# A change to a kernel

A Trainium2 kernel in Tile. Each change is traced through the code before it is run; then its result is given, and at the end why.

## The inputs

From the reference program:

~~~python
D_MODEL = 1024
BATCH = 1
SEQ = 256
DEPTH = 2
CHUNK = 64
Q_BLOCK = 128
EPS = 1e-6
ROPE_THETA = 10000.0
A_HEADS = D_MODEL // 128
A_DK = 64
A_DV = 64
B_HEADS = D_MODEL // 128
B_DH = 64
C_DH = 64
C_DV = 2 * C_DH
C_HEADS = D_MODEL // C_DV
N_GROUPS = 4
EXPERTS_PER_GROUP = 8
TOP_K_IN_GROUP = 2
D_EXPERT = D_MODEL // 2
N_EVEN = (DEPTH + 1) // 2
N_ODD = DEPTH // 2
_EVEN_COLS = (A_HEADS * A_DK, A_HEADS * A_DK, A_HEADS * A_DV, A_HEADS * A_DV,
              B_HEADS * B_DH, B_HEADS * B_DH, B_HEADS * B_DH, B_HEADS)
EVEN_IN = sum(_EVEN_COLS)
EVEN_SPLITS = tuple(int(c) for c in np.cumsum(_EVEN_COLS)[:-1])
EVEN_OUT = A_HEADS * A_DV + B_HEADS * B_DH
ODD_IN = C_HEADS * (2 * C_DH + 2 * C_DH + C_DV)
ODD_OUT = C_HEADS * C_DV
kernel_name = 'hybrid_hgrn2_fox_diffattn_hmoe'
~~~

The reference program's inputs, by name, type and shape:

~~~text
x: float32 [1, 256, 1024]
positions: int32 [1, 256]
hgrn_lb_logits: float32 [2, 512]
norm_mix: float32 [2, 1024]
norm_ffn: float32 [2, 1024]
even_w_in: float32 [1, 1024, 3592]
even_w_out: float32 [1, 1024, 1024]
fox_f_bias: float32 [1, 8]
hgrn_out_norm: float32 [1, 64]
fox_q_norm: float32 [1, 64]
fox_k_norm: float32 [1, 64]
odd_w_in: float32 [1, 1024, 3072]
odd_w_out: float32 [1, 1024, 1024]
diff_q_norm: float32 [1, 64]
diff_k_norm: float32 [1, 64]
diff_lambda_q1: float32 [1, 64]
diff_lambda_k1: float32 [1, 64]
diff_lambda_q2: float32 [1, 64]
diff_lambda_k2: float32 [1, 64]
diff_subln: float32 [1, 128]
moe_router_group: float32 [2, 1024, 4]
moe_router_expert: float32 [2, 4, 1024, 8]
moe_w_gate: float32 [2, 4, 8, 1024, 512]
moe_w_up: float32 [2, 4, 8, 1024, 512]
moe_w_down: float32 [2, 4, 8, 512, 1024]
~~~

## The kernel

This version passes the check below. Parts that the changes do not touch are left out, as marked.

~~~python
import math
from contextlib import ExitStack
import concourse.bass as bass
import concourse.tile as tile
from concourse import mybir
from concourse._compat import with_exitstack
F32 = mybir.dt.float32
F32R = mybir.dt.float32r
I32 = mybir.dt.int32
U32 = mybir.dt.uint32
AF = mybir.ActivationFunctionType
ALU = mybir.AluOpType
AX = mybir.AxisListType
PSUM = bass.MemoryType.PSUM
P = 128
D = 1024
S = 256
NT = S // P
KD = D // P
FE = 512
NE = 32
CAP = 32
NEXTRA = 2 * S // CAP
EPS = 1e-6
NEG = -1e30
LAMBDA_INIT = 0.8 - 0.6 * math.exp(-0.3)
SLOTS = 22
SPLIT = (5, 6)
# ... lines 29 to 31 left out
C_TRI, C_CM, C_LVL, C_SEL, C_IOTA, C_INV = 134, 262, 390, 582, 646, 902
C_E, C_G, C_PAD, C_SUM, C_N = 934, 966, 998, 1038, 1070
V_GM, V_GR, V_GF, V_LB, V_HG, V_SUB, V_LAM, V_FB = 0, 16, 32, 48, 56, 57, 58, 62
V_FQ, V_FK, V_DQ, V_DK, V_N = 70, 71, 72, 136, 200
def _pi2():
    out, rest = [6.28125], 2.0 * math.pi - 6.28125
    for q in (2.0 ** -17, 2.0 ** -27):
        out.append(math.floor(rest / q) * q)
        rest -= out[-1]
    return out + [rest]
PI2 = _pi2()
class Slots:
    def __init__(self, nc, pool, chunks, n, reserve):
        self.nc, self.pool, self.chunks, self.n = nc, pool, chunks, n
        self.live, self.reserve = 0, reserve
        self.issued, self.taken = [], 0
    def tile(self, dt=F32):
        return self.pool.tile([P, 2048], dt, name="w", tag="w", bufs=self.n)
    def alloc(self, dt=F32):
        assert self.reserve > 0
        self.reserve -= 1
        self.live += 1
        return self.tile(dt)
    def hold(self):
        t = self.alloc()
        self.nc.gpsimd.memset(t[:, 0:1], 0.0)
        return t
    def halves(self):
        t = self.hold()
        return t[:, 0:1024], t[:, 1024:2048]
    def free(self, n=1, keep=0):
        self.live -= n
        self.reserve += keep
        self.pump()
    def pump(self, most=1000):
        while most > 0 and self.live + self.reserve < self.n and len(self.issued) < len(self.chunks):
            src, k = self.chunks[len(self.issued)]
            w = self.tile().rearrange("p (k f) -> p k f", k=k)
            self.nc.sync.dma_start(out=w, in_=src)
            self.issued.append(w)
            self.live += 1
            most -= 1
    def take(self):
        self.taken += 1
        return self.issued[self.taken - 1]
class Banks:
    def __init__(self, a, b):
        self.t = (a, b)
    def __getitem__(self, i):
        return self.t[i[1]][i[0], i[2]]
@with_exitstack
def hybrid_kernel(ctx: ExitStack, tc: tile.TileContext, x, pos, vec, wr, wbf, const,
                  w_in0, w_out0, w_in1, w_out1, w_gate, w_up, w_down, out):
    nc = tc.nc
    V, A, G, T = nc.vector, nc.scalar, nc.gpsimd, nc.tensor
    cst = ctx.enter_context(tc.tile_pool(name="cst", bufs=1))
    ring = ctx.enter_context(tc.tile_pool(name="ring", bufs=SLOTS))
    sc = ctx.enter_context(tc.tile_pool(name="sc", bufs=2))
    ps = ctx.enter_context(tc.tile_pool(name="ps", bufs=2, space=PSUM))
    n_small = [0]
    def s2(shape):
        return sc.tile(shape, F32, name="s2", tag="s2", bufs=5)
    def sm(shape, dt=F32):
        n_small[0] += 1
        few = math.prod(shape[1:]) <= 8
        return sc.tile(shape, dt, name=f"sm{n_small[0]}", tag="few" if few else "sm", bufs=16 if few else 7)
    def pa(shape):
        return ps.tile(shape, F32, name="pa", tag="pa", bufs=4)
    def pb(shape):
        return ps.tile(shape, F32, name="pb", tag="pb", bufs=2)
    def pc():
        return Banks(*[ps.tile([P, 512], F32, name="pc", tag="pc", bufs=2) for _ in range(2)])
    h = cst.tile([P, NT, D], F32, name="h")
    ct = cst.tile([P, C_N], F32, name="ct")
    vt = cst.tile([P, V_N], F32, name="vt")
    posi = cst.tile([P, NT], I32, name="posi")
    wrt = cst.tile([P, KD, 40], F32, name="wrt")
    own = cst.tile([P, 512], F32, name="own")
# ... lines 110 to 112 left out
    RA = cst.tile([P, NT, NE], F32, name="RA")
    CW = cst.tile([P, NT, NE], F32, name="CW")
    tab = cst.tile([1, 2 * NEXTRA + 1], I32, name="tab")
    wbh = cst.tile([P, 2, KD, 8], F32R, name="wbh")
    rsm = cst.tile([P, NT], F32, name="rsm")
# ... lines 118 to 130 left out
    def cols(w, j):
        v = w.rearrange("(k p) f -> p k f", p=P)
        return [(v[:, 4 * a:4 * a + 4, 512 * j:512 * j + 512], 4) for a in range(2)]
    def cols_T(w, j):
        v = w.rearrange("(k p) f -> p k f", p=P)
        return [(v[:, :, 512 * j + 256 * a:512 * j + 256 * a + 256], 8) for a in range(2)]
    def rows(w, j):
        v = w.rearrange("(k p) c -> p k c", p=P)
        return [(v[:, 2 * j:2 * j + 2, :], 2)]
# ... lines 140 to 142 left out
    def experts(l):
        r = []
        for e in range(NE):
            i = l * NE + e
            r += [(v[i][:, 4 * a:4 * a + 4, :], 4) for v in (gate_v, up_v) for a in range(2)]
            r += [(down_v[i][:, :, 512 * a:512 * a + 512], 4) for a in range(2)]
        return r
# ... lines 150 to 161 left out
    R = Slots(nc, ring, chunks, SLOTS, RES0)
# ... lines 163 to 166 left out
    nc.sync.dma_start(out=posi, in_=pos)
    def router(l):
        nc.sync.dma_start(out=wrt, in_=wr[:, l])
        G.tensor_tensor(out=wrt, in0=wrt, in1=vt[:, V_GR + 8 * l:V_GR + 8 * l + 8].unsqueeze(2).broadcast_to([P, KD, 40]),
                        op=ALU.mult)
    router(0)
    R.pump()
    def rstd_of(dst, ssq, n):
        A.activation(out=dst, in_=ssq, func=AF.Ln, scale=1.0 / n, bias=eps)
        return A.activation(out=dst, in_=dst, func=AF.Exp, scale=-0.5)
# ... lines 177 to 190 left out
    def norm_factors():
        for t in range(NT):
            ss = sm([P, 2])
            for n in range(2):
                c = slice(512 * n, 512 * n + 512)
                junk = s2([P, 512])
                A.activation(out=junk, in_=h[:, t, c], func=AF.Square, accum_out=ss[:, n:n + 1])
            rs = rsm[:, t:t + 1]
            V.tensor_tensor(out=rs, in0=ss[:, 0:1], in1=ss[:, 1:2], op=ALU.add)
            rstd_of(rs, rs, D)
    def mm3(out, lhsT, rhs, start, stop):
        T.matmul(out=out, lhsT=lhsT[0], rhs=rhs[0], start=start, stop=False)
        T.matmul(out=out, lhsT=lhsT[0], rhs=rhs[1], start=False, stop=False)
        return T.matmul(out=out, lhsT=lhsT[1], rhs=rhs[0], start=False, stop=stop)
    class Weights:
        def __init__(self, n, slots):
            self.n, self.free = n, slots
            self.ready, self.rest = [], []
            self.ahead()
        def ahead(self):
            while self.n > 0 and self.free > 0:
                self.n -= 1
                self.free -= 1
# ... lines 214 to 227 left out
        def next(self):
            self.ahead()
            return self.ready.pop(0)
        def done(self):
            self.free += 1
            R.free(1, keep=1 if self.n > 0 else 0)
    def proj_tok(uT, W):
        pts = [pa([P, 512]) for _ in range(NT)]
        def part(t, k, w):
            W.last = mm3(pts[t], uT(k, t * P, (t + 1) * P), [x[:, k % 2, :] for x in w], k == 0, k == KD - 1)
# ... lines 238 to 244 left out
        for t in range(NT):
            for k in range(4, 8):
                part(t, k, w[k // 2 - 2])
                if t == 1 and k % 2 == 1:
                    W.done()
        return pts
    def proj_T(uT, W):
        pt = pa([P, 2, S])
        for m in range(2):
            hi, lo = W.next()
            for k in range(KD):
                mm3(pt[:, m, :], (hi[:, k, :], lo[:, k, :]), uT(k), k == 0, k == KD - 1)
            W.done()
        return pt
    def keep_busy(n):
        pt = pb([P, 512])
        for _ in range(n):
            last = T.matmul(out=pt, lhsT=ident, rhs=ct[:, 0:512], start=True, stop=True)
        return last
    def head_norm(pt, t):
        pv = pt.rearrange("p (n d) -> p n d", d=64)
        sq = s2([P, 8, 64])
        A.activation(out=sq, in_=pv, func=AF.Square, scale=rsm[:, t:t + 1])
        ss = sm([P, 8])
        V.tensor_reduce(out=ss, in_=sq, axis=AX.X, op=ALU.add)
        rs = sm([P, 8])
        rstd_of(rs, ss, 64)
        V.tensor_scalar(out=rs, in0=rs, scalar1=rsm[:, t:t + 1], scalar2=None, op0=ALU.mult)
        qn = s2([P, 8, 64])
        V.tensor_tensor(out=qn, in0=pv, in1=rs.unsqueeze(2).broadcast_to([P, 8, 64]), op=ALU.mult)
        return qn
    def transpose_heads(qn, dst, t, gain=None):
        pt = pb([P, 4, P])
        q2 = qn.rearrange("p n d -> p (n d)")
        for m in range(4):
            T.transpose(out=pt[:, m, :], in_=q2[:, m * P:(m + 1) * P], identity=ident)
        if gain is None:
            A.copy(out=dst[:, :, t * P:(t + 1) * P], in_=pt)
        else:
            A.mul(out=dst[:, :, t * P:(t + 1) * P], in_=pt, mul=gain)
    def scores(qT, kT, m, L, bias0, bias1):
        pt = pc()
        for q, k, o in ((slice(0, P), slice(0, P), slice(0, P)), (slice(P, S), slice(0, S), slice(P, P + S))):
            for hp in range(2):
                r = slice(64 * hp, 64 * hp + 64)
                T.matmul(out=pt[:, hp, o], lhsT=qT[r, m, q], rhs=kT[r, m, k], start=True, stop=True, tile_position=(64 * hp, 0))
        mx = sm([P, 4])
        for hp in range(2):
# ... lines 293 to 298 left out
        V.tensor_scalar(out=nm, in0=mx, scalar1=-1.0, scalar2=None, op0=ALU.mult)
# ... lines 300 to 307 left out
        V.reciprocal(out=rc, in_=sums)
        return rc
    def p_transposed(probs, PT):
        pt = pc()
        for i, pr in enumerate(probs):
            for b in range(3):
                T.transpose(out=pt[:, i, b * P:(b + 1) * P], in_=pr[:, b * P:(b + 1) * P], identity=ident)
        A.copy(out=PT[:, 0, :], in_=pt[:, 0, 0:384])
        V.tensor_copy(out=PT[:, 1, :], in_=pt[:, 1, 0:384])
    def apply_probs(ot, v0, v1, p0, p1):
        n = range(len(ot))
        for i in n:
            T.matmul(out=ot[i][:, 0:P], lhsT=v0[i], rhs=p0[i][:, 0:P], start=True, stop=True)
        for i in n:
            T.matmul(out=ot[i][:, P:S], lhsT=v0[i], rhs=p0[i][:, P:S], start=True, stop=False)
        for i in n:
            T.matmul(out=ot[i][:, P:S], lhsT=v1[i], rhs=p1[i], start=False, stop=True)
    def maps():
        x = [R.hold() for _ in range(3)]
        PT = [w[:, 768 * i:768 * i + 768].rearrange("p (n c) -> p n c", n=2) for w in x[0:2] for i in range(2)]
        Ls = [[x[2][:, 384 * (2 * i + j):384 * (2 * i + j) + 384] for j in range(2)] for i in range(2)]
        Ls.append([w[:, 1536:1920] for w in x[0:2]])
        return PT, Ls
    class OutProj:
        def __init__(self, W):
            self.acc = [pc(), Banks(pa([P, 512]), pa([P, 512]))]
            self.W = W
        def mm(self, t, n, k, start, stop):
            o, w = self.o
            return mm3(self.acc[t][:, n, :], [a[:, k, t * P:(t + 1) * P] for a in o],
                       [a[:, 0, 512 * n:512 * n + 512] for a in w], start, stop)
        def block(self, o, k, start):
            self.o = o, self.W.next()
            for t in range(NT):
                for n in range(2):
                    self.mm(t, n, k, start, False)
            self.W.done()
        def first(self, o):
            for k in range(4):
                self.block(o, k, k == 0)
            R.free(1)
        def second(self, o):
            for k in range(2):
                self.block(o, k, False)
            self.w = [(o, self.W.next()) for _ in range(2)]
        def finish(self, t, n):
            for k in range(2):
                self.o = self.w[k]
                m = self.mm(t, n, 2 + k, False, k == 1)
            c = slice(512 * n, 512 * n + 512)
            V.tensor_tensor(out=h[:, t, c], in0=h[:, t, c], in1=self.acc[t][:, n, :], op=ALU.add)
            return m
        def done(self):
            for _ in range(2):
                self.W.done()
            R.free(1)
    def even():
        v4 = lambda a: a.rearrange("p (m t) -> p m t", m=4)
        uT, ia, iv = transposed(vt[:, V_GM:V_GM + 8])
        W = Weights(36, SPLIT[0])
        with tc.issue_after(ia.ins):
            norm_factors()
        pr = pb([P, S])
        for t in range(NT):
            T.matmul(out=pr[:, t * P:(t + 1) * P], lhsT=rsm[:, t:t + 1].broadcast_to([P, P]), rhs=ident, start=True,
                     stop=True)
        A.copy(out=RB, in_=pr)
# ... lines 375 to 378 left out
        e2 = sm([P, 2, 4])
        with tc.issue_after(ia.ins), tc.issue_after(iv.ins):
            lbl = vt[:, V_LB:V_LB + 8].rearrange("p (r m) -> p r m", r=2)
            V.tensor_tensor(out=m_, in0=lbl[:, 0, :], in1=lbl[:, 1, :], op=ALU.max)
# ... lines 383 to 415 left out
        for m2 in range(2):
# ... lines 417 to 420 left out
            V.tensor_tensor(out=Aq[:, c, :], in0=q[:, c, :], in1=f[:, c, :], op=ALU.mult)
        with tc.issue_after(last.ins):
            A.preload_act_table_set(SET6)
        pf = pb([8, S])
# ... lines 425 to 429 left out
        V.tensor_tensor(out=z, in0=pf, in1=RB[0:8], op=ALU.mult)
        V.tensor_scalar(out=z, in0=z, scalar1=vt[0:8, V_FB:V_FB + 1], scalar2=None, op0=ALU.add)
        V.scalar_tensor_tensor(out=az, in0=z, scalar=-1.0, in1=z, op0=ALU.mult, op1=ALU.min)
        A.activation(out=az, in_=az, func=AF.Exp)
        A.activation(out=az, in_=az, func=AF.Ln, bias=one[0:8])
        V.scalar_tensor_tensor(out=z, in0=z, scalar=0.0, in1=az, op0=ALU.min, op1=ALU.subtract)
        V.tensor_tensor_scan(out=ncum, data0=one[0:8].broadcast_to([8, S]), data1=z, initial=0.0, op0=ALU.mult,
                             op1=ALU.subtract)
        Tcur = [f_]
        Toff = [0]
        def diag_level(i, rhs):
            pt = pc()
            for m in range(4):
                for t in range(NT):
                    for b in range(4):
                        c = slice(t * P + 32 * b, t * P + 32 * b + 32)
                        for hp in range(2):
                            r = slice(64 * hp, 64 * hp + 64)
                            T.matmul(out=pt[32 * b:32 * b + 32, hp, (2 * m + t) * 32:(2 * m + t) * 32 + 32],
                                     lhsT=B[r, m, c], rhs=rhs[r, m, c], start=True, stop=True,
                                     tile_position=(64 * hp, 32 * b))
            mask = ct[:, C_LVL + 32 * i:C_LVL + 32 * i + 32].bitcast(I32)
            for hp in range(2):
                V.copy_predicated(out=D32[:, hp, :, :], mask=mask.unsqueeze(1).broadcast_to([P, 8, 32]),
                                  data=pt[:, hp, 0:256].rearrange("p (x t) -> p x t", t=32))
        def double(hh):
            x_ = 1024 // (2 * hh)
            av = Aq_.rearrange("p (x two r) -> p x two r", two=2, r=hh)
            bv = B_.rearrange("p (x two r) -> p x two r", two=2, r=hh)
            tv = Tcur[0].rearrange("p (x two) -> p x two", two=2)
            V.tensor_tensor(out=av[:, :, 1, :], in0=av[:, :, 1, :], in1=tv[:, :, 0:1].broadcast_to([P, x_, hh]),
                            op=ALU.mult)
            V.tensor_tensor(out=bv[:, :, 0, :], in0=bv[:, :, 0, :], in1=tv[:, :, 1:2].broadcast_to([P, x_, hh]),
                            op=ALU.mult)
            nt = Ts[:, Toff[0]:Toff[0] + x_]
            Toff[0] += x_
            V.tensor_tensor(out=nt, in0=tv[:, :, 0], in1=tv[:, :, 1], op=ALU.mult)
            Tcur[0] = nt
        def level32():
            pt = pc()
            for m in range(4):
                for t in range(NT):
                    for c2 in range(2):
                        c = t * P + 64 * c2
                        for hp in range(2):
                            r = slice(64 * hp, 64 * hp + 64)
                            T.matmul(out=pt[64 * c2:64 * c2 + 32, hp, (2 * m + t) * 32:(2 * m + t) * 32 + 32],
                                     lhsT=B[r, m, c:c + 32], rhs=Aq[r, m, c + 32:c + 64], start=True, stop=True,
                                     tile_position=(64 * hp, 64 * c2))
            for hp in range(2):
                for c2 in range(2):
# ... lines 481 to 484 left out
        def level64():
            pt = pc()
            for m in range(4):
                for t in range(NT):
                    c = t * P
                    for hp in range(2):
                        r = slice(64 * hp, 64 * hp + 64)
                        T.matmul(out=pt[0:64, hp, (2 * m + t) * 64:(2 * m + t) * 64 + 64],
                                 lhsT=B[r, m, c:c + 64], rhs=Aq[r, m, c + 64:c + P], start=True, stop=True,
                                 tile_position=(64 * hp, 0))
            for hp in range(2):
                src = pt[0:64, hp, :].rearrange("p (m t x) -> p m t x", m=4, t=2)
                A.copy(out=STh[hp][0:64, :, 64:P], in_=src[:, :, 0, :])
                A.copy(out=ST1[0:64, hp, :, 64:P], in_=src[:, :, 1, :])
        def level128():
            pt = pc()
            for m in range(4):
                for hp in range(2):
                    r = slice(64 * hp, 64 * hp + 64)
                    T.matmul(out=pt[:, hp, m * P:(m + 1) * P], lhsT=B[r, m, 0:P], rhs=Aq[r, m, P:S],
                             start=True, stop=True)
            for hp in range(2):
                A.copy(out=STh[hp][:, :, P:S], in_=pt[:, hp, :].rearrange("p (m x) -> p m x", m=4))
# ... lines 508 to 518 left out
        V.tensor_scalar(out=gq, in0=vt[:, V_FQ:V_FQ + 1], scalar1=0.125, scalar2=None, op0=ALU.mult)
# ... lines 520 to 528 left out
        def softmax(m):
            L = Ls[m % 3]
# ... lines 531 to 550 left out
        for t, pt in enumerate(proj_tok(uT, W)):
            A.mul(out=va[:, t, :], in_=pt, mul=rsm[:, t:t + 1])
        oA, oB = (tuple(v4(a[:, 1024 * i:1024 * i + 1024]) for i in range(2)) for a in [R.alloc(F32R), R.alloc(F32R)])
        def pv(m, v, s0, s1):
            ot = pb([P, S])
            c = [slice((2 * m + hp) * 64, (2 * m + hp) * 64 + 64) for hp in range(2)]
            apply_probs([ot[64 * hp:64 * hp + 64] for hp in range(2)], [v[:, 0, i] for i in c], [v[:, 1, i] for i in c],
                        [s0(hp) for hp in range(2)], [s1(hp) for hp in range(2)])
            return ot
# ... lines 560 to 570 left out
        for t, pt in enumerate(proj_tok(uT, W)):
            A.mul(out=vb[:, t, :], in_=pt, mul=rsm[:, t:t + 1])
        R.free(2)
        for m in range(4):
# ... lines 575 to 589 left out
        op = OutProj(W)
        op.first(oB)
        R.free(1)
        op.second(oA)
        return op
    def rope_tables():
        posf = sm([P, NT])
        V.tensor_copy(out=posf, in_=posi)
        ang = sm([P, NT, 32])
        V.tensor_tensor(out=ang, in0=ct[:, C_INV:C_INV + 32].unsqueeze(1).broadcast_to([P, NT, 32]),
                        in1=posf.unsqueeze(2).broadcast_to([P, NT, 32]), op=ALU.mult)
        turns = sm([P, NT, 32])
        V.tensor_scalar(out=turns, in0=ang, scalar1=1.0 / (2.0 * math.pi), scalar2=None, op0=ALU.mult)
        V.tensor_scalar(out=turns, in0=turns, scalar1=12582912.0, scalar2=None, op0=ALU.add)
        V.tensor_scalar(out=turns, in0=turns, scalar1=12582912.0, scalar2=None, op0=ALU.subtract)
        for c in PI2:
            V.scalar_tensor_tensor(out=ang, in0=turns, scalar=-c, in1=ang, op0=ALU.mult, op1=ALU.add)
        V.tensor_scalar(out=ang, in0=ang, scalar1=3.141592, scalar2=-3.141592, op0=ALU.min, op1=ALU.max)
        sin = sm([P, NT, 32])
        cos = sm([P, NT, 32])
        A.activation(out=sin, in_=ang, func=AF.Sin)
        A.activation(out=cos, in_=ang, func=AF.Sin, scale=0.5)
        V.tensor_tensor(out=cos, in0=cos, in1=cos, op=ALU.mult)
        V.tensor_scalar(out=cos, in0=cos, scalar1=-2.0, scalar2=1.0, op0=ALU.mult, op1=ALU.add)
        for i, (off, scale) in enumerate(((V_DQ, 0.125), (V_DK, 1.0))):
            gv = vt[:, off:off + 64].rearrange("p (a b) -> p a b", a=2).unsqueeze(1).broadcast_to([P, NT, 2, 32])
            for j, tr in enumerate((cos, sin)):
                dst = rope_t[:, 2 * i + j].rearrange("p t (a b) -> p t a b", a=2)
                G.tensor_tensor(out=dst, in0=gv, in1=tr.unsqueeze(2).broadcast_to([P, NT, 2, 32]), op=ALU.mult)
                if scale != 1.0:
                    G.tensor_scalar(out=dst, in0=dst, scalar1=scale, scalar2=None, op0=ALU.mult)
    def odd():
        uT, ia, _ = transposed(vt[:, V_GM + 8:V_GM + 16])
        W = Weights(32, SPLIT[1])
        with tc.issue_after(ia.ins):
            norm_factors()
        lamv = vt[0:64, V_LAM:V_LAM + 4].rearrange("p (a b) -> p a b", b=2)
        pr = sm([64, 2])
        V.tensor_tensor(out=pr, in0=lamv[:, :, 0], in1=lamv[:, :, 1], op=ALU.mult)
        pl = pb([P, 2])
        T.matmul(out=pl, lhsT=ct[0:64, C_ONE:C_ONE + 1].broadcast_to([64, P]), rhs=pr, start=True, stop=True)
# ... lines 631 to 633 left out
        V.tensor_scalar(out=nlam, in0=el[:, 1:2], scalar1=el[:, 0:1], scalar2=-LAMBDA_INIT, op0=ALU.subtract,
                        op1=ALU.add)
        subl = sm([P, 1])
        V.tensor_scalar(out=subl, in0=vt[:, V_SUB:V_SUB + 1], scalar1=1.0 - LAMBDA_INIT, scalar2=None, op0=ALU.mult)
        km = s2([P, 3, P])
        V.memset(km[:, 1, :], 0.0)
        for i in (0, 2):
            V.tensor_copy(out=km[:, i, :].rearrange("p (a b) -> p a b", a=2),
                          in_=ct[:, C_KM:C_KM + 2].unsqueeze(2).broadcast_to([P, 2, 64]))
        kmf = km.rearrange("p a b -> p (a b)")
        v4 = lambda a: a.rearrange("p (m t) -> p m t", m=4)
        qT = [v4(a) for a in R.halves()]
        kT = [v4(a) for a in R.halves()]
        vv = [a.rearrange("p (t c) -> p t c", t=NT) for a in R.halves()]
        PT, Ls = maps()
        def rope(pt, i, t):
            qn = head_norm(pt, t)
            a = s2([P, 8, 2, 32])
            b = s2([P, 8, 2, 32])
            q4 = qn.rearrange("p n (a d) -> p n a d", a=2)
            cgt, sgt = (rope_t[:, 2 * i + j, t, :].unsqueeze(1).broadcast_to([P, 8, 64]) for j in range(2))
            V.tensor_tensor(out=a.rearrange("p n a d -> p n (a d)"), in0=qn, in1=cgt, op=ALU.mult)
            G.tensor_tensor(out=b.rearrange("p n a d -> p n (a d)"), in0=qn, in1=sgt, op=ALU.mult)
            V.tensor_tensor(out=q4[:, :, 0, :], in0=a[:, :, 0, :], in1=b[:, :, 1, :], op=ALU.subtract)
            V.tensor_tensor(out=q4[:, :, 1, :], in0=a[:, :, 1, :], in1=b[:, :, 0, :], op=ALU.add)
            return qn
        def soft(hd):
            L = Ls[hd % 3]
            rc = scores(qT[hd // 4], kT[hd // 4], hd % 4, L, lambda hp: kmf[:, 0:P], lambda hp: kmf[:, P:384])
            V.tensor_scalar(out=rc[:, 2:4], in0=rc[:, 2:4], scalar1=nlam, scalar2=None, op0=ALU.mult)
            for t in range(NT):
                c = slice(0, P) if t == 0 else slice(P, P + S)
                V.tensor_scalar(out=L[1][:, c], in0=L[1][:, c], scalar1=rc[:, 2 + t:3 + t], scalar2=None,
                                op0=ALU.mult)
                V.scalar_tensor_tensor(out=L[0][:, c], in0=L[0][:, c], scalar=rc[:, t:t + 1], in1=L[1][:, c],
                                       op0=ALU.mult, op1=ALU.add)
            return L[0]
        def head_out(hd):
            ot = pb([P, S])
            c = slice((hd % 4) * P, (hd % 4) * P + P)
            v = vv[hd // 4]
            pt_ = PT[hd // 2][:, hd % 2, :]
            apply_probs([ot], [v[:, 0, c]], [v[:, 1, c]], [pt_[:, 0:S]], [pt_[:, S:384]])
            sq = s2([P, S])
            A.activation(out=sq, in_=ot, func=AF.Square)
            o = s2([P, S])
            V.tensor_scalar(out=o, in0=ot, scalar1=subl, scalar2=None, op0=ALU.mult)
            pn = pb([P, S])
            T.matmul(out=pn, lhsT=one.broadcast_to([P, P]), rhs=sq, start=True, stop=True)
            rs = s2([P, S])
            rstd_of(rs, pn, P)
            V.tensor_tensor(out=o, in0=o, in1=rs, op=ALU.mult)
            hi, lo = (a[:, hd % 4, :] for a in o_[hd // 4])
            A.copy(out=hi, in_=o)
            V.tensor_tensor(out=lo, in0=o, in1=hi.bitcast(F32), op=ALU.subtract)
        def heads_in(half, i):
            for t, pt in enumerate(proj_tok(uT, W)):
                transpose_heads(rope(pt, i, t), (qT, kT)[i][half], t)
        def values(half):
            for t, pt in enumerate(proj_tok(uT, W)):
                A.mul(out=vv[half][:, t, :], in_=pt, mul=rsm[:, t:t + 1])
        def probs(pair, step, *args):
            p = [soft(2 * pair), soft(2 * pair + 1)]
            step(*args)
            with tc.issue_after(W.last.ins):
                p_transposed(p, PT[pair])
        heads_in(0, 0)
        heads_in(0, 1)
        probs(0, heads_in, 1, 0)
        probs(1, heads_in, 1, 1)
        probs(2, values, 0)
        p_transposed([soft(6), soft(7)], PT[3])
        R.free(2, keep=2)
        for half in range(2):
            if half == 1:
                values(1)
            if half == 0:
                o_ = [tuple(v4(a[:, 1024 * i:1024 * i + 1024]) for i in range(2))
                      for a in [R.alloc(F32R), R.alloc(F32R)]]
            for hd in range(4 * half, 4 * half + 4):
                head_out(hd)
        R.free(6, keep=1)
        op = OutProj(W)
        op.first(o_[0])
        op.second(o_[1])
        return op
    def moe(l, op):
        gain = vt[:, V_GF + 8 * l:V_GF + 8 * l + 8]
        hk = h.rearrange("p t (q k) -> p t k q", k=KD)
        work = [R.alloc()]
        hT = work[0].rearrange("p (t k q) -> p t k q", t=NT, k=KD)
        OH = sc.tile([P, NT, 4, CAP], F32, name="OH", tag="OH", bufs=1)
        Am = sm([P, NT, NE])
        Er = ct[:, C_E:C_E + NE]
        ss = [sm([P, 2]) for _ in range(NT)]
        def turn(t, n):
            c = slice(512 * n, 512 * n + 512)
            pt = pb([P, 4, P])
            for k in range(4):
                last = T.transpose(out=pt[:, k, :], in_=h[:, t, 512 * n + P * k:512 * n + P * k + P], identity=ident)
            a = A.copy(out=hT[:, t, 4 * n:4 * n + 4, :], in_=pt)
            junk = s2([P, 512])
            if (t, n) == (1, 1):
                V.tensor_tensor_reduce(out=junk, in0=h[:, t, c], in1=h[:, t, c], scale=1.0, scalar=0.0, op0=ALU.mult,
                                       op1=ALU.add, accum_out=ss[t][:, n:n + 1])
            else:
                with tc.issue_after(a.ins):
                    A.activation(out=junk, in_=h[:, t, c], func=AF.Square, accum_out=ss[t][:, n:n + 1])
            if n == 1:
                rs = rsm[:, t:t + 1]
                V.tensor_tensor(out=rs, in0=ss[t][:, 0:1], in1=ss[t][:, 1:2], op=ALU.add)
                rstd_of(rs, rs, D)
            return last
        pls = []
        def logits(t, n):
            if n == 0:
                pls.append(pa([P, 40]))
            for k in range(4 * n, 4 * n + 4):
                last = T.matmul(out=pls[t], lhsT=hT[:, t, k, :], rhs=wrt[:, k, :], start=k == 0, stop=k == KD - 1)
            return last
        def choose(t, pl):
            lg = sm([P, 40])
            V.scalar_tensor_tensor(out=lg, in0=pl, scalar=rsm[:, t:t + 1], in1=ct[:, C_PAD:C_PAD + 40], op0=ALU.mult, op1=ALU.add)
            gv = sm([P, 8])
            gi = sm([P, 8], U32)
            gf = sm([P, 1])
            V.max(out=gv, in_=lg[:, 0:8])
            V.max_index(out=gi, in_max=gv, in_values=lg[:, 0:8])
            V.tensor_copy(out=gf, in_=gi[:, 0:1])
            el = sm([P, NE])
            V.tensor_scalar(out=el, in0=ct[:, C_G:C_G + NE], scalar1=gf, scalar2=NEG, op0=ALU.not_equal, op1=ALU.mult)
            V.tensor_tensor(out=el, in0=el, in1=lg[:, 8:40], op=ALU.add)
            ev = sm([P, 8])
            ei = sm([P, 8], U32)
            ef = sm([P, 2])
            V.max(out=ev, in_=el)
            V.max_index(out=ei, in_max=ev, in_values=el)
            V.tensor_copy(out=ef, in_=ei[:, 0:2])
            o1 = sm([P, NE])
            V.tensor_scalar(out=o1, in0=Er, scalar1=ef[:, 0:1], scalar2=None, op0=ALU.is_equal)
            V.scalar_tensor_tensor(out=Am[:, t, :], in0=Er, scalar=ef[:, 1:2], in1=o1, op0=ALU.is_equal, op1=ALU.add)
            return lg, gv, ev, ef, o1
        def rank(t):
            pr = pa([P, NE])
            if t > 0:
                T.matmul(out=pr, lhsT=one.broadcast_to([P, P]), rhs=Am[:, 0, :], start=True, stop=False)
            T.matmul(out=pr, lhsT=tri, rhs=Am[:, t, :], start=t == 0, stop=True)
            V.tensor_tensor(out=RA[:, t, :], in0=pr, in1=Am[:, t, :], op=ALU.mult)
            slots_of(t, 0)
        def weigh(t, lg, gv, ev, ef, o1):
            ge = sm([P, 4])
            sg = sm([P, 1])
            V.tensor_scalar(out=ge, in0=lg[:, 0:4], scalar1=gv[:, 0:1], scalar2=None, op0=ALU.subtract)
            A.activation(out=ge, in_=ge, func=AF.Exp, accum_out=sg)
            w2 = sm([P, 2])
            V.tensor_tensor(out=w2[:, 1:2], in0=ev[:, 1:2], in1=ev[:, 0:1], op=ALU.subtract)
            A.activation(out=w2[:, 1:2], in_=w2[:, 1:2], func=AF.Exp)
            V.tensor_scalar(out=w2[:, 0:1], in0=w2[:, 1:2], scalar1=1.0, scalar2=sg, op0=ALU.add, op1=ALU.mult)
            V.reciprocal(out=w2[:, 0:1], in_=w2[:, 0:1])
            V.tensor_tensor(out=w2[:, 1:2], in0=w2[:, 1:2], in1=w2[:, 0:1], op=ALU.mult)
            V.tensor_scalar(out=CW[:, t, :], in0=Er, scalar1=ef[:, 1:2], scalar2=w2[:, 1:2], op0=ALU.is_equal,
                            op1=ALU.mult)
            V.scalar_tensor_tensor(out=CW[:, t, :], in0=o1, scalar=w2[:, 0:1], in1=CW[:, t, :], op0=ALU.mult,
                                   op1=ALU.add)
        def slots_of(t, qd):
            V.tensor_tensor(out=OH[:, t], in0=RA[:, t, 4 * qd:4 * qd + 4].unsqueeze(2).broadcast_to([P, 4, CAP]),
                            in1=ct[:, C_IOTA:C_IOTA + CAP].unsqueeze(1).broadcast_to([P, 4, CAP]), op=ALU.is_equal)
        def count():
            pn = pb([NE, 2])
            for t in range(NT):
                T.matmul(out=pn[:, 0:1], lhsT=Am[:, t, :], rhs=one, start=t == 0, stop=t == NT - 1)
            cnt = sm([NE, 1])
            V.tensor_copy(out=cnt, in_=pn[:, 0:1])
            more = sm([NE, S // CAP])
            V.tensor_scalar(out=more, in0=ct[0:NE, C_IOTA + CAP - 1:C_IOTA + S:CAP], scalar1=cnt, scalar2=None,
                            op0=ALU.is_lt)
            xe = sm([NE, 1])
            V.tensor_reduce(out=xe, in_=more, axis=AX.X, op=ALU.add)
            T.matmul(out=pn[:, 1:2], lhsT=tri[0:NE, 0:NE], rhs=xe, start=True, stop=True)
            cs = sm([NE, 1])
            V.tensor_copy(out=cs, in_=pn[:, 1:2])
            past = sm([NE, NEXTRA])
            V.tensor_scalar(out=past, in0=ct[0:NE, C_IOTA:C_IOTA + NEXTRA], scalar1=cs, scalar2=None, op0=ALU.is_gt)
            px = pb([1, 64])
            T.matmul(out=px[:, 0:NEXTRA], lhsT=ct[0:NE, C_ONE:C_ONE + 1], rhs=past, start=True, stop=True)
            T.matmul(out=px[:, NEXTRA:2 * NEXTRA], lhsT=xe, rhs=past, start=True, stop=True)
            T.matmul(out=px[:, 2 * NEXTRA:2 * NEXTRA + 1], lhsT=ct[0:NE, C_ONE:C_ONE + 1], rhs=xe, start=True,
                     stop=True)
            tabf = sm([1, 2 * NEXTRA + 1])
            V.tensor_copy(out=tabf, in_=px[:, 0:2 * NEXTRA + 1])
            off = tabf[:, NEXTRA:2 * NEXTRA]
            V.tensor_tensor(out=off, in0=ct[0:1, C_IOTA:C_IOTA + NEXTRA], in1=off, op=ALU.subtract)
            V.tensor_scalar(out=off, in0=off, scalar1=float(CAP), scalar2=None, op0=ALU.mult)
            V.tensor_copy(out=tab, in_=tabf)
        gb = gain.unsqueeze(2)
        def buffers(qd):
            w = work[qd % 2]
            return w[:, 0:1024].rearrange("p (k s) -> p k s", k=KD), w[:, 1024:2048]
        def chosen(qd):
            og = s2([P, NT, 4 * CAP])
            for t in range(NT):
                if qd > 0:
                    slots_of(t, qd)
                v = V.tensor_scalar(out=og[:, t, :], in0=OH[:, t].rearrange("p e s -> p (e s)"),
                                    scalar1=rsm[:, t:t + 1], scalar2=None, op0=ALU.mult)
            return og, v
        def inputs(xg, og, n):
            pt = pb([P, 4, P])
            for k in range(4):
                for t in range(NT):
                    T.matmul(out=pt[:, k, :], lhsT=hk[:, t, 4 * n + k, :], rhs=og[:, t, :], start=t == 0,
                             stop=t == NT - 1)
            V.tensor_tensor(out=xg[:, 4 * n:4 * n + 4, :], in0=pt, in1=gb[:, 4 * n:4 * n + 4].broadcast_to([P, 4, P]),
                            op=ALU.mult)
        def gather(qd):
            xg = buffers(qd)[0]
            og, _ = chosen(qd)
            for n in range(2):
                inputs(xg, og, n)
            return xg
        def scatter_rows(qd):
            Sm = s2([P, S])
            pt = pb([P, S])
            for t in range(NT):
                ow = s2([P, 4, 32])
                G.tensor_tensor(out=ow, in0=OH[:, t],
                                in1=CW[:, t, 4 * qd:4 * qd + 4].unsqueeze(2).broadcast_to([P, 4, CAP]), op=ALU.mult)
                T.transpose(out=pt[:, t * P:(t + 1) * P], in_=ow.rearrange("p e s -> p (e s)"), identity=ident)
            A.copy(out=Sm, in_=pt)
            return Sm
        silu = [None]
        def hidden(*gp):
            tp = pb([P, 4, 64])
            for i, g in enumerate(gp):
                gs = s2([P, 4, P])
                A.copy(out=gs, in_=g.rearrange("p (f k) -> p k f", k=4))
                c, r = (slice(0, 64), sel) if len(gp) == 1 else (slice(32 * i, 32 * i + 32), ct[:, C_SUM:C_SUM + 32])
                for k in range(4):
                    T.matmul(out=tp[:, k, c], lhsT=gs[:, k, :], rhs=r, start=True, stop=True)
            hid = sc.tile([P, 4, 32], F32, name="hid", tag="hid", bufs=2)
            silu[0] = A.activation(out=hid, in_=tp[:, :, 0:32], func=AF.Silu)
            V.tensor_tensor(out=hid, in0=hid, in1=tp[:, :, 32:64], op=ALU.mult)
            return hid
        def extra(iv):
            e = nc.values_load(tab[:, bass.ds(iv, 1)], min_val=0, max_val=NE - 1)
            off = nc.values_load(tab[:, bass.ds(iv + NEXTRA, 1)], min_val=0, max_val=S - CAP)
            xg = s2([P, KD, 32])
            pt = pb([P, KD, 32])
            oh = sm([P, NT, 32])
            og = sm([P, NT, 32])
            for t in range(NT):
                V.tensor_tensor(out=oh[:, t, :], in0=RA[:, t, bass.ds(e, 1)].broadcast_to([P, 32]),
                                in1=ct[:, bass.ds(off + C_IOTA, 32)], op=ALU.is_equal)
                V.tensor_scalar(out=og[:, t, :], in0=oh[:, t, :], scalar1=rsm[:, t:t + 1], scalar2=None, op0=ALU.mult)
            for k in range(KD):
                for t in range(NT):
                    T.matmul(out=pt[:, k, :], lhsT=hk[:, t, k, :], rhs=og[:, t, :], start=t == 0, stop=t == NT - 1)
            V.tensor_tensor(out=xg, in0=pt, in1=gb.broadcast_to([P, KD, 32]), op=ALU.mult)
            pt = pb([32, S])
            Sm = s2([32, S])
            for t in range(NT):
                V.tensor_tensor(out=oh[:, t, :], in0=oh[:, t, :], in1=CW[:, t, bass.ds(e, 1)].broadcast_to([P, 32]),
                                op=ALU.mult)
                T.transpose(out=pt[:, t * P:(t + 1) * P], in_=oh[:, t, :], identity=ident)
            A.copy(out=Sm, in_=pt)
            gp = pa([P, 512])
            wb = [work[1][:, 512 * i:512 * i + 512] for i in range(2)]
            for x_, wx in enumerate((w_gate, w_up)):
                wv = wx.rearrange("l g e d f -> (l g e d) f")[bass.ds(e * D + l * NE * D, D), :]
                wv = wv.rearrange("(p k) f -> p k f", k=KD)
                for k in range(KD):
                    nc.gpsimd.dma_start(out=wb[k % 2], in_=wv[:, k, :])
                    j = 2 * x_ + k // 4
                    T.matmul(out=gp[32 * j:32 * j + 32, :], lhsT=xg[:, k, :], rhs=wb[k % 2], start=k % 4 == 0,
                             stop=k % 4 == 3, tile_position=(0, 32 * j))
            hid = hidden(gp)
            wv = w_down.rearrange("l g e d f -> (l g e d) f")[bass.ds(e * FE + l * NE * FE, FE), :]
            wv = wv.rearrange("(p k) f -> p k f", k=4)
            dp = pa([P, 256])
            for k in range(4):
                for n in range(2):
                    nc.gpsimd.dma_start(out=wb[n], in_=wv[:, k, 512 * n:512 * n + 512])
                    for j in (2 * n, 2 * n + 1):
                        T.matmul(out=dp[32 * j:32 * j + 32, :], lhsT=hid[:, k, :],
                                 rhs=wb[n][:, 256 * (j % 2):256 * (j % 2) + 256], start=k == 0, stop=k == 3,
                                 tile_position=(0, 32 * j))
            ys = s2([32, 512])
            for n in range(2):
                for j in range(2):
                    V.tensor_copy(out=ys[:, 256 * j:256 * j + 256], in_=dp[64 * n + 32 * j:64 * n + 32 * j + 32, :])
                for t in range(NT):
                    T.matmul(out=y[t][:, n, :], lhsT=Sm[:, t * P:(t + 1) * P], rhs=ys, start=False, stop=False)
        last = op.finish(0, 0)
        for step, t, n in ((op.finish, 0, 1), (turn, 0, 0), (op.finish, 1, 0), (turn, 0, 1), (logits, 0, 0),
                           (op.finish, 1, 1), (turn, 1, 0), (logits, 0, 1), (logits, 1, 0), (turn, 1, 1),
                           (lambda t, n: keep_busy(1), 1, 1), (logits, 1, 1), (lambda t, n: keep_busy(3), 1, 1)):
            with tc.issue_after(last.ins):
                last = step(t, n)
        op.done()
        picks = [choose(t, pls[t]) for t in range(NT)]
        with tc.issue_after(last.ins):
            for t in range(NT):
                rank(t)
        def first():
            xg = buffers(0)[0]
            og, v = chosen(0)
            gp = [pa([P, 512]) for _ in range(2)]
            w = [R.take() for _ in range(4)]
            for n in range(2):
                inputs(xg, og, n)
                for x_ in range(2):
                    for k in range(4):
                        gi = T.matmul(out=gp[x_][32 * k:32 * k + 32, :], lhsT=xg[:, 4 * n + k, 0:CAP],
                                      rhs=w[2 * x_ + n][:, k, :], start=n == 0, stop=n == 1, tile_position=(0, 32 * k))
                    R.free(1)
            with tc.issue_after(gi.ins), tc.issue_after(v.ins):
                for t in range(NT):
                    weigh(t, *picks[t])
                count()
                return xg, scatter_rows(0), gp
        xg, Sm, gp0 = first()
        y = [pc(), Banks(pa([P, 512]), pa([P, 512]))]
        def scatter(qd, ys, n):
            for t in range(NT):
                T.matmul(out=y[t][:, n, :], lhsT=Sm[:, t * P:(t + 1) * P], rhs=ys[:, n * 512:(n + 1) * 512],
                         start=qd == 0, stop=qd == 7)
        def finish_y(n):
            for t in range(NT):
                c = slice(n * 512, (n + 1) * 512)
                V.tensor_tensor(out=h[:, t, c], in0=h[:, t, c], in1=y[t][:, n, :], op=ALU.add)
                if l == 1:
                    nc.sync.dma_start(out=out[t * P:(t + 1) * P, c], in_=h[:, t, c])
        spare = 0
        for qd in range(8):
            if qd == 4:
                n_extra = nc.values_load(tab[:, 2 * NEXTRA:2 * NEXTRA + 1], min_val=0, max_val=NEXTRA)
                with tc.If(n_extra > 0):
                    with tc.For_i(0, n_extra, 1) as iv:
                        extra(iv)
            if qd == 7 and l == 0:
                spare = RES1 - 2
            ys = buffers(qd)[1]
            for es in range(4):
                last = qd == 7 and es == 3
                if qd == 0 and es == 0:
                    hid = hidden(*gp0)
                else:
                    w = [R.take() for _ in range(4)]
                    gp = pa([P, 512])
                    for kk in range(4):
                        for j in range(4):
                            T.matmul(out=gp[32 * j:32 * j + 32, :], lhsT=xg[:, 4 * (j % 2) + kk, 32 * es:32 * es + 32],
                                     rhs=w[j][:, kk, :], start=kk == 0, stop=kk == 3, tile_position=(0, 32 * j))
                    R.free(4, keep=min(spare, 4))
                    spare -= min(spare, 4)
                    hid = hidden(gp)
                if l == 0 and qd == 0 and es == 0:
                    with tc.issue_after(silu[0].ins):
                        rope_tables()
                    router(1)
                w = [R.take() for _ in range(2)]
                dp = pa([P, 256])
                def down(js):
                    for k in range(4):
                        for j in js:
                            T.matmul(out=dp[32 * j:32 * j + 32, :], lhsT=hid[:, k, :],
                                     rhs=w[j // 2][:, k, 256 * (j % 2):256 * (j % 2) + 256], start=k == 0, stop=k == 3,
                                     tile_position=(0, 32 * j))
                    for j in js:
                        (V.tensor_copy if j % 2 else A.copy)(out=ys[32 * es:32 * es + 32, 256 * j:256 * j + 256],
                                                             in_=dp[32 * j:32 * j + 32, :])
                if not last:
                    down(range(4))
                    R.free(2, keep=1 if qd == 0 and es == 0 else 0)
                else:
                    for n in range(2):
                        down((2 * n, 2 * n + 1))
                        scatter(qd, ys, n)
                        finish_y(n)
                    R.free(2)
                if es == 2 and qd == 0:
                    work.append(R.alloc())
                if es == 2 and qd < 7:
                    nxt = gather(qd + 1), scatter_rows(qd + 1)
            if qd < 7:
                for n in range(2):
                    scatter(qd, ys, n)
                xg, Sm = nxt
        R.free(2, keep=2 if l == 0 else 0)
        if l == 0:
            with tc.issue_after(silu[0].ins):
                A.preload_act_table_set(SET6)
    for l, mixer in enumerate((even, odd)):
        moe(l, mixer())
def _consts():
    import numpy as np
    c = np.zeros((P, C_N), np.float32)
    i = np.arange(P)
    c[:, C_ID:C_ID + P] = np.eye(P)
    c[:, C_EPS] = EPS
    c[:, C_ONE] = 1
    c[:64, C_HP] = 1
    c[64:, C_HP + 1] = 1
    c[:64, C_KM + 1] = NEG
    c[:, C_TRI:C_TRI + P] = i[:, None] <= i[None, :]
    c[:, C_CM:C_CM + P] = np.where(i[None, :] <= i[:, None], 0.0, NEG)
    s, t = i % 32, np.arange(32)
    c[:, C_LVL:C_LVL + 32] = s[:, None] == t[None, :]
    for n, hh in enumerate((1, 2, 4, 8, 16)):
        m = ((s[:, None] // (2 * hh) == t[None, :] // (2 * hh)) & (s[:, None] // hh % 2 == 0)
             & (t[None, :] // hh % 2 == 1))
        c[:, C_LVL + 32 * (n + 1):C_LVL + 32 * (n + 2)] = m
    j = np.arange(64)
    c[:, C_SEL:C_SEL + 64] = (i[:, None] // 64 == j[None, :] // 32) & (i[:, None] % 32 == j[None, :] % 32)
    c[:, C_SUM:C_SUM + 32] = i[:, None] % 32 == t[None, :]
    c[:, C_IOTA:C_IOTA + 256] = 1 + np.arange(256)
    c[:, C_INV:C_INV + 32] = (10000.0 ** (-np.arange(32) / 32)).astype(np.float32)
    c[:, C_E:C_E + NE] = np.arange(NE)
    c[:, C_G:C_G + NE] = np.arange(NE) // 8
    c[:, C_PAD + 4:C_PAD + 8] = NEG
    return c
def _layout(inp):
    import numpy as np
    g = lambda n: np.asarray(inp[n])
    v = np.zeros((P, V_N), np.float32)
    for l in range(2):
        v[:, V_GM + 8 * l:V_GM + 8 * l + 8] = g("norm_mix")[l].reshape(KD, P).T
        v[:, V_GR + 8 * l:V_GR + 8 * l + 8] = g("norm_ffn")[l].reshape(KD, P).T
        v[:, V_GF + 8 * l:V_GF + 8 * l + 8] = g("norm_ffn")[l].reshape(P, KD)
    v[:, V_LB:V_LB + 8] = g("hgrn_lb_logits").reshape(2, 4, P).transpose(2, 0, 1).reshape(P, 8)
    v[:, V_HG] = np.tile(g("hgrn_out_norm")[0], 2)
    v[:, V_SUB] = g("diff_subln")[0]
    for n, name in enumerate(("q1", "k1", "q2", "k2")):
        v[:64, V_LAM + n] = g("diff_lambda_" + name)[0]
    v[:8, V_FB] = g("fox_f_bias")[0]
    v[:, V_FQ] = np.tile(g("fox_q_norm")[0], 2)
    v[:, V_FK] = np.tile(g("fox_k_norm")[0], 2)
    v[:, V_DQ:V_DQ + 64] = g("diff_q_norm")[0]
    v[:, V_DK:V_DK + 64] = g("diff_k_norm")[0]
    wr = np.zeros((2, D, 40), np.float32)
    wr[:, :, 0:4] = g("moe_router_group")
    wr[:, :, 8:40] = g("moe_router_expert").transpose(0, 2, 1, 3).reshape(2, D, NE)
    w0 = g("even_w_in")[0]
    arrays = {
        "x": g("x")[0],
        "pos": g("positions")[0].reshape(NT, P).T,
        "vec": v,
        "wr": wr.reshape(2, KD, P, 40).transpose(2, 0, 1, 3),
        "wbf": w0[:, 3584:3592].reshape(KD, P, 8).transpose(1, 0, 2),
        "const": _consts(),
        "w_in0": w0, "w_out0": g("even_w_out")[0], "w_in1": g("odd_w_in")[0], "w_out1": g("odd_w_out")[0],
        "w_gate": g("moe_w_gate"), "w_up": g("moe_w_up"), "w_down": g("moe_w_down"),
    }
    return {k: np.ascontiguousarray(a) for k, a in arrays.items()}
def kernel(**inputs):
    import concourse.bacc as bacc
    import numpy as np
    from concourse.bass_utils import run_bass_kernel_spmd
    nc = bacc.Bacc("TRN2", target_bir_lowering=False, num_devices=1)
    arrays = _layout(inputs)
    args = [nc.dram_tensor(k, a.shape, mybir.dt.from_np(a.dtype), kind="ExternalInput").ap()
            for k, a in arrays.items()]
    out = nc.dram_tensor("out", (S, D), F32, kind="ExternalOutput").ap()
    with tile.TileContext(nc) as tc:
        hybrid_kernel(tc, *args, out)
    r = run_bass_kernel_spmd(nc, [arrays], core_ids=[0])
    return np.asarray(r.results[0]["out"]).reshape(1, S, D)
~~~

## The check

Each version is built for the chip and then run in the instruction-level simulator with its race detector on. The run must end, and the outputs must be finite and agree with the reference within bounds. A version can fail by a data race, a semaphore race, a deadlock, NaN or inf, wrong values, a read of memory that it has not written, or a refusal by the build. The simulator fills memory that was never written with NaN and refuses most reads of bytes that still belong to an earlier tile. Tile gives a tile its slot at its first write; tiles of one tag take their slots in the order in which the code first writes them, while other ready work may be reordered; a deadlock over slots is found when the kernel is built. The race detector takes semaphore waits and drains, with what follows from them, as order. Queue order serves between TensorE's matmuls and transposes, except in the row-tile case below; on another engine it does not order a compute instruction's write after an earlier compute instruction's read, whatever the distance. It also counts as data races, when nothing orders them, two engines on one PSUM bank and 32-partition quadrant, reads included; two matmuls from different row tiles of one tiling mode into one bank and quadrant; and two Pool instructions in which different Q7 cores both read or both write the same 16 partitions, the cores being counted from each operand's start partition. A wait on an engine's compute instruction covers its earlier compute instructions. Most reads of SBUF or PSUM bytes last written under another tensor's name are refused, padding included.

## Change 1, to the kernel above

~~~diff
--- before.py
+++ after.py
@@ -834,9 +834,9 @@
             for t in range(NT):
                 if qd > 0:
                     slots_of(t, qd)
-                v = V.tensor_scalar(out=og[:, t, :], in0=OH[:, t].rearrange("p e s -> p (e s)"),
-                                    scalar1=rsm[:, t:t + 1], scalar2=None, op0=ALU.mult)
-            return og, v
+                V.tensor_scalar(out=og[:, t, :], in0=OH[:, t].rearrange("p e s -> p (e s)"),
+                                scalar1=rsm[:, t:t + 1], scalar2=None, op0=ALU.mult)
+            return og
         def inputs(xg, og, n):
             pt = pb([P, 4, P])
             for k in range(4):
@@ -847,7 +847,7 @@
                             op=ALU.mult)
         def gather(qd):
             xg = buffers(qd)[0]
-            og, _ = chosen(qd)
+            og = chosen(qd)
             for n in range(2):
                 inputs(xg, og, n)
             return xg
@@ -936,22 +936,18 @@
                 rank(t)
         def first():
             xg = buffers(0)[0]
-            og, v = chosen(0)
+            og = chosen(0)
             gp = [pa([P, 512]) for _ in range(2)]
             w = [R.take() for _ in range(4)]
             for n in range(2):
                 inputs(xg, og, n)
                 for x_ in range(2):
                     for k in range(4):
-                        gi = T.matmul(out=gp[x_][32 * k:32 * k + 32, :], lhsT=xg[:, 4 * n + k, 0:CAP],
-                                      rhs=w[2 * x_ + n][:, k, :], start=n == 0, stop=n == 1, tile_position=(0, 32 * k))
+                        T.matmul(out=gp[x_][32 * k:32 * k + 32, :], lhsT=xg[:, 4 * n + k, 0:CAP],
+                                 rhs=w[2 * x_ + n][:, k, :], start=n == 0, stop=n == 1, tile_position=(0, 32 * k))
                     R.free(1)
-            with tc.issue_after(gi.ins), tc.issue_after(v.ins):
-                for t in range(NT):
-                    weigh(t, *picks[t])
-                count()
-                return xg, scatter_rows(0), gp
-        xg, Sm, gp0 = first()
+            return xg, gp
+        xg, gp0 = first()
         y = [pc(), Banks(pa([P, 512]), pa([P, 512]))]
         def scatter(qd, ys, n):
             for t in range(NT):
@@ -987,24 +983,30 @@
                     R.free(4, keep=min(spare, 4))
                     spare -= min(spare, 4)
                     hid = hidden(gp)
-                if l == 0 and qd == 0 and es == 0:
-                    with tc.issue_after(silu[0].ins):
-                        rope_tables()
-                    router(1)
                 w = [R.take() for _ in range(2)]
                 dp = pa([P, 256])
                 def down(js):
                     for k in range(4):
                         for j in js:
-                            T.matmul(out=dp[32 * j:32 * j + 32, :], lhsT=hid[:, k, :],
-                                     rhs=w[j // 2][:, k, 256 * (j % 2):256 * (j % 2) + 256], start=k == 0, stop=k == 3,
-                                     tile_position=(0, 32 * j))
+                            m = T.matmul(out=dp[32 * j:32 * j + 32, :], lhsT=hid[:, k, :],
+                                         rhs=w[j // 2][:, k, 256 * (j % 2):256 * (j % 2) + 256], start=k == 0,
+                                         stop=k == 3, tile_position=(0, 32 * j))
                     for j in js:
                         (V.tensor_copy if j % 2 else A.copy)(out=ys[32 * es:32 * es + 32, 256 * j:256 * j + 256],
                                                              in_=dp[32 * j:32 * j + 32, :])
+                    return m
                 if not last:
-                    down(range(4))
+                    m = down(range(4))
                     R.free(2, keep=1 if qd == 0 and es == 0 else 0)
+                if qd == 0 and es == 0:
+                    with tc.issue_after(m.ins), tc.issue_after(silu[0].ins):
+                        for t in range(NT):
+                            weigh(t, *picks[t])
+                        count()
+                        Sm = scatter_rows(0)
+                        if l == 0:
+                            rope_tables()
+                            router(1)
                 else:
                     for n in range(2):
                         down((2 * n, 2 * n + 1))
~~~

### Trace

1. Hunks, in order.
   - `chosen` returns `og` alone, and `gather` takes that single value (tag s2).
   - `first` loses the block with `weigh`, `count` and `scatter_rows(0)`, and returns `xg, gp`.
   - `rope_tables()` and `router(1)` leave their place before `w = [R.take() ...]`.
   - `down` returns its last matmul `m` (PSUM tile `dp`, tag pa).
   - A new `if qd == 0 and es == 0:` holds `weigh`, `count`, `Sm = scatter_rows(0)`, `rope_tables` and `router(1)`. It stands between the `if not last:` body and the old `else:`.

2. Names. Is `Sm` bound before `scatter` reads it? `scatter` closes over `moe`'s `Sm`, which is now assigned at qd 0, es 0 and later by `xg, Sm = nxt`. The new assignment comes first. `m` is bound at es 0 because `last` is False there. `silu[0]` is bound by `hidden(*gp0)`. `picks` is made before `first`. No undefined name appears.

3. Moved reads. `CW` is read by `scatter_rows(0)` after `weigh` in the same block. `tab` is first read at qd == 4. `OH` for quarter 0 is written by `slots_of(t, 0)` in `rank`, and is overwritten by `chosen(1)` only at es 2, after `scatter_rows(0)` has been traced. `RB`-style tables of the next layer are read only in `odd`. Tile orders these through the tile accesses.

4. Added edges. `tc.issue_after(m.ins)` puts T instructions of the block behind `m`, and `tc.issue_after(silu[0].ins)` puts A instructions behind the silu. `m` depends on `hid`, which depends on the silu and on `gp0`; none of these needs `Sm`, `CW` or `tab`. Those edges close no cycle.

5. Which `if` owns the `else:` now? Its indentation equals that of `if qd == 0 and es == 0:`, and that statement stands directly before it. So the pair is no longer `if not last / else`. The branches by hand:
   - qd 0, es 0: `down(range(4))`, `R.free(2, keep=1)`, then the moved block.
   - qd 0, es 1: `down(range(4))`, `R.free(2)`, then the else body: `down((0,1))`, `scatter(0, ys, 0)`, `finish_y(0)`, the same for n = 1, and `R.free(2)` again.
   - qd 3, es 2: the same double pass.
   - qd 7, es 3: only the else body, as intended.
   
   So 30 of the 32 trips run `down` twice, scatter, add `y` into `h`, and free two slots too many.

6. Do the extra reads hit unwritten bytes? At qd 0, es 1, `ys` is `work[0][:, 1024:2048]`, and rows 64 to 127 are not yet written by `down`. `hT = work[0].rearrange(...)` covers all 2 * 8 * 128 = 2048 columns of that same tile, and `turn` wrote them. The bytes are stale but finite and under the same tile, so neither NaN nor a refused read follows there.

7. Do the values survive? `finish_y` has `h = h + y` on each of those trips, from a partial, partly stale `y`. `hk` is a view of `h`, so later `gather` calls read altered rows as well. If execution reaches the output, the result is far off the reference.

8. Slot accounting. `free` does `self.live -= n` and then `pump`, which issues while `live + reserve < 22`. Each extra `R.free(2)` lets two more chunk tiles be traced than the 22 slots of tag w allow. `reserve` is not changed by the extra frees, so `assert self.reserve > 0` is not hit by them. The second `down` still reads `w` after the first free; a tile's release depends on all its accessors, so this is only a later release.

9. First consequence, layer 0, `work.append(R.alloc())` at es 2. The proper count leaves one slot for it: 20 chunks, `work[0]`, and one reserved. Two excess frees (es 1 and es 2) put 4 more chunks in front, so up to 24 chunks precede `work[1]`. With `work[0]` that makes 26 tiles for 22 slots. The es 3 gate and up matmuls read `work[0]` and four chunks, and can free four slots before `work[1]` is written by `gather(1)`. This is borderline, and no lock is proved here.

10. Does the excess grow? It is 2 per doubled trip, 30 trips, so 60 by the end of layer 0's `moe`. `pump` has then traced about 60 chunks beyond the ring, as long as the chunk list lasts. The list still holds the odd mixer's weights and 32 experts * 6 = 192 chunks for layer 1, which is enough.

11. Next, `odd` traces `R.halves()` for qT, kT and vv and then `maps()`: six `hold` calls, each a memset into a tag-w tile. Their first writes come after the first writes of all those chunk DMAs, since tiles of one tag are first written in code order. `Weights(32, ...)` names 32 mixer chunks. The exact chunk list (lines left out) is not visible, but with roughly 60 extra in front plus the ring's normal look-ahead, several dozen layer 1 expert chunks precede the holds.

12. Can those expert chunks drain? Expert chunks are read only in `moe(1, ...)`, which needs `op` from `odd`, which needs qT, kT and vv, whose memsets need slots. Even if every mixer chunk were consumed, the expert chunks queued ahead of the holds exceed 22 and would fill the ring. The mixer waits for a slot, and the slots wait for the mixer. `memset(t[:, 0:1], 0.0)` cannot be moved ahead of them, because the order within the tag is fixed. That is a cycle over slots, found when the kernel is built.

13. Remaining places. PSUM is reused through Tile tiles; `y` is restarted with `start=qd == 0` and read by V, which Tile serialises by bank. Repeated DMAs from `h` to `out` in layer 1 are tracked too. Nothing there comes before the build.

14. Weighing. Two faults found here come from the captured `else:`: wrong sums in `h`, which need a run, and over-issue of ring tiles, which the build meets first. The expected outcome is a deadlock over slots, with wrong values as the alternative should scheduling somehow complete.

Verdict before the run: it deadlocks (chance of passing: 2 in 100).

### Result

The version deadlocked.

~~~text
DeadlockException: Deadlock detected!
Tile w_4754 (needed by I-4755, InstDMACopy from kernel.py::70) is waiting for a slot of tag 'w' (without tag= or offset=, a tile's tag is its name) of pool 'ring' (bufs=22); all of that tag's slots are held by w_4472, w_4474, w_4493, w_4495, w_4497, w_4499, w_4532, w_4534, w_4564, w_4566, w_4619, w_4621, w_4623, w_4625, w_4658, w_4660, w_4690, w_4692, w_4715, w_4717, w_4719, w_4721.
If the tiles on a line above must be live at the same time, raise bufs= for their tag or give some of them another tag.
  line 1099, in kernel: with tile.TileContext(nc) as tc:
~~~

## Trying a fix

Step 5 found the captured `else:`, and step 8 the over-issue. The message matches: `w_4754`, needed by `I-4755`, an `InstDMACopy`, is a chunk load, not step 12's memset, refused because 22 ring tiles hold all 22 slots of `w`. The last-trip body needs its own condition.

~~~diff
--- before.py
+++ after.py
@@ -1008,5 +1008,5 @@
                             rope_tables()
                             router(1)
-                else:
+                if last:
                     for n in range(2):
                         down((2 * n, 2 * n + 1))
~~~

Each trip again runs `down` over its four blocks once and frees two slots; only qd 7, es 3 scatters and finishes. The moved block keeps its place, and its edges wait on `m` and the silu, neither of which needs `Sm`, `CW` or `tab`. `Am`, `lg`, `el` and `o1` fill the seven `sm` buffers, but their readers precede `past`. The remaining risk is an ordering that the deadlock hid; a pass is likely. Chance of passing: 88 in 100.

The patched version passed the check.

The run confirms that the patched version builds and keeps its outputs within bounds; it was not run on a chip. It does not test the forecast's buffer count separately. The patch cures the fault: the extra work and frees are gone, no order is added, and the whole move of the block stays, so nothing is given up. Nesting the moved block inside the `if not last:` body would mend it as well.

## Why change 1 failed

The code sets the rule: a trip may free only the chunks it takes, because `pump` turns every drop of `live` that `keep` does not hold back into a chunk load while the list lasts, and the tiles of tag `w` are first written in code order. Before the change, the `else:` directly under `if not last:` kept the two bodies apart, so the second `R.free(2)` replaced the first instead of adding to it.

On a chip. The build stops while the instructions are being ordered, so no program exists and nothing reaches a chip.

On a chip. The build stops while the instructions are being ordered, so no program exists and nothing reaches a chip.

The trace in hindsight. Step 5 decided it, and steps 8 and 10 gave the right arithmetic. Step 11 is false in "`Weights(32, ...)` names 32 mixer chunks". `ODD_IN` is 3072, and 1024 x (3072 + 1024) weights over 128 x 2048 per chunk make 16 ring chunks; 32 counts the units that `next()` hands out. Fewer mixer chunks bring the expert chunks forward sooner.

The tile that waits is a chunk load, so the message does not show the memset of step 12 waiting. Steps 11 and 12 partly rest on the omitted chunk list and `ahead`, so which chunks held the ring is only likely. The wrong sums of steps 5 and 7 were not run; the patched version does not have them.

Steps 6 and 14 missed a third fault by looking only at `work[0]`. At qd 1, es 0 the captured `scatter` reads all 128 rows of `ys` in `work[1]`, where `down` has written only rows 0 to 31 and `gather(1)` only columns 0 to 1023. Those bytes are not written under that tile, so a run would have been refused there at the latest, before any wrong output.

To carry over. When a block is moved next to an `if`/`else`, check which `if` the `else:` now follows, then recount the frees per trip against the slots of the ring.
